# A change to a kernel

A Trainium2 kernel in raw Bass. Each change is traced through the code before it is run; then its result is given, and at the end why.

## The inputs

From the reference program:

~~~python
D_MODEL = 1024
BATCH = 1
SEQ = 512
DEPTH = 1
GRID_W = 64
CTX_LEN = 256
N_MIXERS = 2
N_CONV_LAYERS = (DEPTH + N_MIXERS - 1) // N_MIXERS
N_DELTA_LAYERS = DEPTH // N_MIXERS
CONV_WIDTH = 31
DN_HEADS = 8
DN_HEAD_DIM = D_MODEL // DN_HEADS
DN_SHORT_CONV = 5
DN_CHUNK = 64
N_DIRS = 2
DN_QKV = 3 * D_MODEL
DN_IN = 4 * D_MODEL + 2 * N_DIRS * DN_HEADS
FFN_HIDDEN = 4 * D_MODEL
EPS = 1e-6
DEPTH_2 = 2
N_DIFF_HEADS = 6
DIFF_HEAD_DIM = 64
DIFF_V_DIM = 2 * DIFF_HEAD_DIM
N_FOURIER_GROUPS = 4
FOURIER_GROUP_DIM = 64
ATTN_QK_W = N_DIFF_HEADS * 2 * DIFF_HEAD_DIM
ATTN_V_W = N_DIFF_HEADS * DIFF_V_DIM
FOURIER_W = N_FOURIER_GROUPS * FOURIER_GROUP_DIM
EVEN_IN_W = 2 * ATTN_QK_W + ATTN_V_W + FOURIER_W
EVEN_MIX_W = ATTN_V_W + FOURIER_W
CONV_K = 3
N_EXPERTS = 16
EC_CAPACITY_FACTOR = 2
D_EXPERT = 1024
ROPE_BASE = 10000.0
Q_BLOCK = 128
N_EVEN = (DEPTH_2 + 1) // 2
N_ODD = DEPTH_2 // 2
_drawn_inputs = setup_inputs
def setup_inputs(seed=0):
    out = dict(first_inputs(seed))
    for name, value in second_inputs(seed + 1).items():
        if name != "x":
            out[name + "_2"] = value
    return out
def setup_inputs(seed=0):
    import zlib
    import numpy as np
    out = dict(_drawn_inputs(seed))
    spreads = {}
    factors = {'norm1_g': 8.0,
     'norm2_g': 4.751,
     'conv_b_pw1': 8.0,
     'conv_b_dw': 6.403,
     'conv_ln_g': 8.0,
     'conv_ln_b': 8.0,
     'conv_b_pw2': 6.919,
     'norm_mix_2': 4.344,
     'norm_ffn_2': 5.709,
     'attn_q_norm_2': 8.0,
     'attn_k_norm_2': 8.0,
     'lam_q2_2': 3.125,
     'lam_k2_2': 2.686,
     'attn_subln_2': 8.0}
    for name, (base, spread) in spreads.items():
        noise = np.random.default_rng([zlib.crc32(name.encode()), seed]).standard_normal(out[name].shape)
        drawn = base * np.exp(spread * noise) if base else spread * noise
        out[name] = __import__('jax').numpy.asarray(drawn.astype(out[name].dtype))
    for name, factor in factors.items():
        out[name] = (out[name] * factor).astype(out[name].dtype)
    return out
~~~

## The kernel

This version passes the check below. Parts that the changes do not touch are left out, as marked.

~~~python
from contextlib import ExitStack
import numpy as np
import concourse.bass as bass
from concourse import mybir
F32 = mybir.dt.float32
ALU = mybir.AluOpType
ACT = mybir.ActivationFunctionType
AX = mybir.AxisListType
P = 128
D = 1024
DT = D // P
N = 512
# ... lines 13 to 16 left out
SEGS = 8
SEG = 64
TAPS = 31
PAD = TAPS // 2
SHIFTS = 4
ROUNDS = (TAPS + SHIFTS - 1) // SHIFTS
SEGP = SEG + SHIFTS * (ROUNDS - 1)
UREP = SHIFTS * SEGS * SEGP
HEADS = 6
HD = 64
QKW = HEADS * 2 * HD
E = 16
CAP = 2 * N // E
PAIRS = E // 2
# ... lines 31 to 39 stand in the diff
MOD_SUMS = {3: (3, 1), 4: (3, 2), 5: (4, 1), 6: (5, 1), 7: (6, 1), 8: (7, 1), 9: (8, 1)}
SUM_AFTER = {29: 3, 34: 4, 47: 5, 59: 6, 72: 7, 89: 8, 101: 9}
TURN_AFTER = {32: 3, 37: 4, 50: 5, 62: 6, 75: 7, 92: 8, 104: 9}
MLP_LOADS = [("w", 0), ("w", 1), ("mod", 0), ("mod", 1), ("w", 2), ("mod", 2), ("w", 3), ("mod", 3), ("w", 4), ("mod", 4),
# ... lines 44 to 51 left out
COL = {}
_at = 0
for _n, _w in (
    ("c", 8), ("c2", 8), ("cctx", 8), ("norm1_g", 8), ("norm2_g", 8), ("final_g", 8), ("b_pw1", 16), ("b_dw", 8),
# ... lines 56 to 66 stand in the diff
               ("iota", CAP), ("stack", 32), ("cos", NT * HD), ("sin", NT * HD), ("um", N)):
    KCOL[_n] = (_at, _w)
    _at += _w
KW = _at
K_FIRST = KCOL["upto"][0]
K_LAST = KCOL["um"][0]
def constants():
    k = np.zeros((P, KW), np.float32)
    def put(name, a):
        at, w = KCOL[name]
        k[:, at:at + w] = a
    put("ident", np.eye(P))
    put("ones_d", np.full((P, P), 1.0 / D))
# ... lines 80 to 101 left out
def block_kernel(nc, A, out):
# ... lines 103 to 108 left out
    def tiles(engines):
        t0 = len(tile_by)
        tile_by.extend(engines)
        return t0
    def add(src, release, slot=None):
        n = len(stream)
        stream.append((src, n % RING if slot is None else slot))
        owner_release.append(release)
        return n
    def add_mod(rnd):
        a, part = divmod(rnd, 3)
        return [add(mods[a][256 * b:256 * b + 256, 2048 * part:2048 * part + 2048].rearrange("(k p) n -> p k n", p=P),
                    ("mod_row", rnd + 1)) for b in range(4)]
    T_X = tiles(["dve"] * 8)
    T_V = tiles(["dve"])
    B_MOD = {0: add_mod(0)}
    T_PW1, T_CV, B_PW1 = {}, {}, {}
# ... lines 126 to 133 stand in the diff
    for b in range(4):
        B_PW1[b] = add([pw1_rows[:, :, 256 * b + D * (1 - m):256 * b + D * (1 - m) + 256] for m in range(2)],
                       ("tile_done", T_PW1[2 * b + 1] + 2))
    B_MOD[1] = add_mod(1)
    B_MOD[2] = add_mod(2)
    T_PW2 = tiles(["act"] * 8)
    B_PW2 = [add(blk(A["conv_w_pw2"][0], 0, b * N), ("tile_done", T_PW2 + 4 * b + 4)) for b in range(2)]
    T_W1, T_W2 = {}, {}
    for half in range(2):
        T_W1[half] = tiles(["dve", "act", "dve", "dve"] * 4)
        T_W2[half] = tiles(["dve"] * 8)
# ... lines 145 to 153 left out
                release = ("tile_done", T_W2[half] + 4 * nh + 3) if kq else ("w2_half", 2 * half + nh + 1)
# ... lines 155 to 222 left out
    with ExitStack() as ctx:
        def sb(name, shape, dt=F32):
            return ctx.enter_context(nc.sbuf_tensor(name, shape, dt))
        S = {}
# ... lines 227 to 229 left out
        psum = ctx.enter_context(nc.psum_tensor("psum", [P, 8, 512], F32))
        STAT, MISC = 6, 7
        SCATTER = (6, 7, 4)
        ring = sb("ring", [P, RING * BLK])
        xT = sb("xT", [P, DT, N])
# ... lines 235 to 241 stand in the diff
        modv = sb("modv", [P, 4, 48])
        gain = sb("gain", [P, 8, DT])
        gain1 = sb("gain1", [P, DT])
        sq = sb("sq", [P, 2, N])
        rms = sb("rms", [P, N])
        rstd = sb("rstd", [P, N])
        tmp = sb("tmp", [P, 2, N])
        eps = sb("eps", [P, 1])
        n_tok = sb("n_tok", [P, 2, NT])
        ntok = sb("ntok", [P, 48])
        one = sb("one", [P, 1])
        eps_v = sb("eps_v", [P, 1])
        gqk = sb("gqk", [P, 3])
        g_row = sb("g_row", [P, 2, HD])
        qk_ms = sb("qk_ms", [P, 15, 8])
        lam_in = sb("lam_in", [P, 4, HD])
# ... lines 258 to 265 left out
        def const(name):
            at, w = KCOL[name]
            return K[:, at:at + w]
# ... lines 269 to 295 left out
        vec_rows = carve(arena, 2 * UREP, 6, P)
        hT_flat = hT[:, :, :].rearrange("p a b -> p (a b)")
        x_tok = hT[:, :, :].rearrange("p a b -> p (a b)").rearrange("p (t d) -> p t d", t=NT)
        urep = [carve(arena, b * UREP, SHIFTS, SEGS, SEGP) for b in range(2)]
        cv = carve(arena, 2 * UREP, DT, N)
        taps = [buf[:, :, :].rearrange("p a b -> p (a b)").rearrange("p (g c i) -> p g c i", g=ROUNDS, c=SHIFTS)
                for buf in (sq, tmp)]
# ... lines 303 to 308 stand in the diff
        t3_h = t1[1]
        mlp_sum = [carve(ring, 6144 + 1024 * m, 4, H) for m in range(2)] + [carve(arena, 8192 + 1024 * m, 4, H) for m in range(2)]
        late_sq = [tmp[:, 0, :], tmp[:, 1, :], rstd[:, :]]
        um = carve(K, KCOL["um"][0], 2, H)
        u3 = carve(rstd, 0, 2, H)
        feature_w = carve(ntok, 0, DT, 2)
        x_ms, x_rms, x_inv = (carve(ntok, 16 + 8 * m, 2, NT) for m in range(3))
        c_ms, c_rms, c_inv = (ntok[:, 40 + 2 * m:42 + 2 * m] for m in range(3))
        x_sum = [carve(arena, 10240 + N * m, N) for m in range(2)]
        x_sq = [sq[:, 0, :], sq[:, 1, :], tmp[:, 0, :], tmp[:, 1, :], carve(arena, 11264, N), carve(arena, 11776, N)]
# ... lines 319 to 331 left out
        in_m1, in_u2 = carve(rms, 0, 2, H), carve(rstd, 0, 2, H)
# ... lines 333 to 368 left out
        for name in (
            "vec_in", "taps_in", "x_in", "ctx_in", "const_in", "const_rest", "small_in", "stored",
            "tile_done", "act_free", "dve_free", "act_link", "dve_link", "pool_link", "pads_zero",
            "tap_pad", "taps_ready", "c_silu", "mod_part", "w2_half", "mod_row",
# ... lines 373 to 385 stand in the diff
            "hsum_ready", "wsum_ready", "part_done", "m1_copied", "part_read", "conv3_done", "mixed_ready",
        ):
            sem(name)
        FREE = {"act": S["act_free"], "dve": S["dve_free"]}
        def emptied(t0):
            return lambda j: (FREE[tile_free[t0 + j][0]], tile_free[t0 + j][1])
# ... lines 392 to 421 left out
        TURNS = ([(4, [raw_x[0][:, N * t + P * h:N * t + P * h + P] for t in range(NT)], qT[:, h, :], None) for h in range(4)]
# ... lines 423 to 442 left out
        def rows(eng, dst, src, landing="vec_in"):
            eng.dma_start(dst, src).then_inc(S[landing], 16)
        block = ctx.enter_context(nc.Block())
        @block.sync
        def _(sp):
            def load(n):
# ... lines 449 to 452 left out
                if isinstance(src, list):
                    for m, dst in enumerate(slot_like(slot, src)):
                        sp.dma_start(dst, src[m]).then_inc(landed[slot], 16)
# ... lines 456 to 500 left out
                sp.wait_ge(S["tile_done"], (T_U[-1] if layer else T_WO + 4) + 4)
# ... lines 502 to 531 left out
            def load_taps():
                for g in range(ROUNDS):
                    n = min(SHIFTS, TAPS - SHIFTS * g)
                    rows(sp, vec_rows[32 * (g % 4):32 * (g % 4) + 32, 3 + g // 4, 0:32 * n]
# ... lines 536 to 542 stand in the diff
                for m, name in enumerate(("lam_q1_2", "lam_k1_2", "lam_q2_2", "lam_k2_2")):
                    sp.dma_start(lam_in[:, m, :], A[name][0].partition_broadcast(P)).then_inc(S["small_in"], 16)
                for m, name in enumerate(("attn_q_norm_2", "attn_k_norm_2")):
                    sp.dma_start(g_row[:, m, :], A[name][0].partition_broadcast(P)).then_inc(S["small_in"], 16)
# ... lines 547 to 576 left out
        def _(pool):
# ... lines 578 to 582 left out
            pool.memset(cpad[:, :, :], 0.0).then_inc(S["pads_zero"], 1)
            pool.memset(eps[:, :], EPS).then_inc(S["pads_zero"], 1)
            pool.memset(one[:, :], 1.0).then_inc(S["pads_zero"], 1)
            pool.memset(eps_v[:, :], EPS * P).then_inc(S["pads_zero"], 1)
            pool.memset(arena[:, 0:2 * UREP], 0.0).then_inc(S["pads_zero"], 1)
# ... lines 588 to 599 left out
            def sum_squares(n, heads=False):
                for j in range(1, SUMMED[n]):
                    g = DT * n + j - (DT - SUMMED[MIX1] if n > MIX1 else 0)
                    pool.wait_ge(S["sq_ready"], g + 1)
                    if j == 1:
# ... lines 605 to 609 left out
                        pool.tensor_tensor(rms[:, :], sq[:, 0, :], sq[:, 1, :], ALU.add).then_inc(S["sq_used"], 2)
                    else:
                        pool.tensor_tensor(rms[:, :], rms[:, :], sq[:, g % 2, :], ALU.add).then_inc(S["sq_used"], 1)
                    pool.wait_ge(S["sq_used"], g + 1)
            made = []
            def make_gain(n, v, part, g):
# ... lines 616 to 619 left out
                pool.tensor_tensor(gain[:, n, :], gain1[:, :], vecT[:, COL[g[0]] + g[1]:COL[g[0]] + g[1] + 8],
# ... lines 621 to 623 left out
            final_g = vecT[:, COL["final_g"]:COL["final_g"] + 8]
            pool.wait_ge(S["const_in"], 16)
            pool.tensor_copy(feature_w[:, :, 0], const("ones_d")[:, 0:DT]).then_inc(S["feature_w"], 1)
            pool.tensor_tensor(feature_w[:, :, 1], final_g, final_g, ALU.mult).then_inc(S["feature_w"], 1)
            pool.wait_ge(S["feature_w"], 2)
            pool.tensor_tensor(feature_w[:, :, 1], feature_w[:, :, 1], feature_w[:, :, 0], ALU.mult).then_inc(S["feature_w"], 1)
            stack = const("stack").unsqueeze(1).unsqueeze(1).to_broadcast([P, ROUNDS, SHIFTS, 32])
            w_dw = vecT[:, COL["w_dw"]:COL["w_dw"] + ROUNDS * 32].rearrange("p (g q) -> p g q", g=ROUNDS)
            pool.wait_ge(S["const_rest"], 16)
            for m, j in enumerate(PE_CONV):
# ... lines 634 to 640 stand in the diff
            mod_bias(1)
            mod_bias(2)
            made.append(len(made) + 1)
            pool.tensor_tensor(gain[:, 7, :], modv[:, 0, 16:24], vecT[:, COL["b_pw2"]:COL["b_pw2"] + 8], ALU.mult)\
# ... lines 645 to 660 left out
            pool.wait_ge(S["lam_sum"], 2)
            for layer in range(2):
                for m, v in enumerate((gain[:, ROUTE_GAIN[layer], :], modv[:, ROUTE_MOD[layer], 24:32])):
                    pool.tensor_copy(affine[:, 2 * layer + m, :, :], v.rearrange("p (h q) -> p h q", h=2))\
                        .then_inc(S["affine_in"], 1)
            for layer in range(2):
                g = gain[:, ROUTE_GAIN[layer], :].unsqueeze(2).to_broadcast([P, DT, E])
                pool.tensor_tensor(rw_gain[:, layer, :, :], rw[:, layer, :, :], g, ALU.mult).then_inc(S["router_gain"], 1)
            used = 0
            for m in range(1, 4):
                for c in range(2):
                    pool.wait_ge(S["x_sq"], 2 * m + c + 1)
                    if used >= 2:
                        pool.wait_ge(S["x_sq_used"], used - 1)
                    used += 1
                    pool.tensor_tensor(x_sum[c], x_sum[c], x_sq[2 * m - 2 + c], ALU.add).then_inc(S["x_sq_used"], 1)
            for m, lo in ((0, H), (1, 0)):
                for i in range(2):
                    for c in range(2):
                        pool.wait_ge(S["x_sq"], 9 + 2 * m + c)
                        pool.wait_ge(S["x_sq_used"], used - 1)
                        used += 1
                        pool.tensor_tensor(x_sum[c][:, lo:lo + H], x_sum[c][:, lo:lo + H],
                                           x_sq[2 * m + c][:, H * i:H * i + H], ALU.add).then_inc(S["x_sq_used"], 1)
            link(pool.tensor_scalar(g_row[:, 0, :], g_row[:, 0, :], HD ** -0.5, None, ALU.mult))
            pool.wait_ge(S["x_mlp"], 8)
            for m in range(2):
                pool.tensor_tensor(rope_cos[m], wave_cos, g_row[:, m, :].unsqueeze(1).to_broadcast([P, NT, HD]), ALU.mult)\
                    .then_inc(S["rope_tab"], 1)
                own, sin, g = (x.rearrange("p t (a b c) -> p t a b c", a=2, b=2) for x in
                               (rope_sin[m], wave_sin, g_row[:, m, :].unsqueeze(1).to_broadcast([P, NT, HD])))
                for b in range(2):
                    pool.tensor_tensor(own[:, :, :, b, :], sin[:, :, :, b, :], g[:, :, :, 1 - b, :], ALU.mult)\
                        .then_inc(S["rope_tab"], 1)
# ... lines 695 to 699 left out
        def _(act):
# ... lines 701 to 727 left out
            def root(n, width=N):
# ... lines 729 to 731 left out
                act.activation(rms[:, 0:width], psum[:, STAT, 0:width], ACT.Sqrt, bias=eps[:, 0:1])\
                    .then_inc(S["rms_ready"], 1)
# ... lines 734 to 737 left out
            def token_root(n):
# ... lines 739 to 742 left out
                act.activation(n_tok[:, 0, :], psum[:, STAT, 0:NT], ACT.Sqrt, bias=eps[:, 0:1])\
                    .then_inc(S["rms_ready"], 1)
# ... lines 745 to 749 left out
            def shift(n, dst, bias, func=ACT.Identity):
                for j in range(DT):
                    act.wait_ge(S["scaled"], DT * SCALES[n] + j + 1)
                    act.activation(dst[:, j, :], dst[:, j, :], func, bias=bias[:, j:j + 1]).then_inc(S["h_ready"], 1)
            def mod_row(s):
                act.wait_ge(S["mod_row"], s + 1)
                act.activation(mod_rows[:, :], psum[:, MISC, :], ACT.Copy, scale=1.0 if s < 3 else float(P))\
                    .then_inc(S["mod_row_sb"], 1)
# ... lines 758 to 764 left out
            act.wait_ge(S["pads_zero"], 5)
# ... lines 766 to 768 left out
            act.activation(cpad[:, :, 0:3], vecT[:, 0:24].rearrange("p (i k) -> p k i", i=3), ACT.Silu)\
                .then_inc(S["c_silu"], 1)
            mod_row(0)
# ... lines 772 to 774 left out
            def pw1(j):
                for m, dst in enumerate((glu_s, glu_a)):
                    t = T_PW1[j] + m
                    act.wait_ge(S["tile_done"], t + 1)
                    if j - 2 in PE_CONV:
                        act.wait_ge(S["u_ready"], PE_CONV.index(j - 2) + 1)
                    elif j >= 2:
                        act.wait_ge(S["u_own"], DVE_CONV.index(j - 2) + 1)
                    col = COL["b_pw1"] + (8 if m == 0 else 0) + j
                    act.activation(dst[:, j % 2, :], psum[:, t % 6, :], ACT.Sigmoid if m == 0 else ACT.Identity,
# ... lines 785 to 809 stand in the diff
            act.wait_ge(S["mean_done"], 1)
            act.activation(tmp[:, 0, :], psum[:, STAT, :], ACT.Copy).then_inc(S["mean_sb"], 1)
            squares(LN, cv, lambda j: (S["centered"], j + 1))
            root(LN)
            shift(LN, hT, vecT[:, COL["ln_b"]:COL["ln_b"] + 8], ACT.Silu)
            mod_row(2)
# ... lines 816 to 819 left out
                act.wait_ge(S["tile_done"], t + 1)
# ... lines 821 to 835 left out
            def m1_copy(unit, t, part):
# ... lines 837 to 839 left out
                act.activation(um, bank_pair(t + 1), ACT.Copy).then_inc(S["mlp_m1"], 1)
            def hid_square(dst, src, freed=None):
# ... lines 842 to 847 left out
                act.activation(dst, dst, ACT.Square).then_inc(S["hid_ready"], 1)
# ... lines 849 to 858 left out
                    act.wait_ge(S["tile_done"], t + 2)
# ... lines 860 to 873 left out
            def x_square(dst, tile, lo, n, weighted):
# ... lines 875 to 884 left out
                ins.then_inc(S["x_sq"], 1)
# ... lines 886 to 890 left out
            act.wait_ge(S["tile_done"], T_W1[1] + 16)
# ... lines 892 to 894 left out
            ins.then_inc(S["c_ms"], 1)
            act.wait_ge(S["c_ms"], 1)
            act.activation(c_rms, c_ms, ACT.Sqrt, scale=1.0 / D, bias=eps[:, 0:1]).then_inc(S["c_rms"], 1)
            act.wait_ge(S["x_mlp"], 2 * 3 + 1)
            act.wait_ge(S["x_sq_used"], 2)
# ... lines 900 to 902 left out
            act.wait_ge(S["x_sq_used"], 4)
            for c in range(2):
                x_square(x_sq[2 + c], 4, 0, 2, c)
            act.wait_ge(S["x_mlp"], 2 * 3 + 2)
            act.wait_ge(S["x_sq_used"], 6)
# ... lines 908 to 910 left out
            act.wait_ge(S["x_ms_sb"], 2)
            act.activation(x_rms, x_ms, ACT.Sqrt).then_inc(S["x_rms"], 1)
            shift(MIX0, hT, modv[:, 1, 0:8])
            for m in range(4):
                act.wait_ge(S["tile_done"], T_C + m + 1)
# ... lines 916 to 922 left out
            act.wait_ge(S["lam_sum"], 2)
            act.activation(lam[:, 2:4], lam[:, 0:2], ACT.Exp).then_inc(S["lam_exp"], 1)
            def qk_square(n, src):
                if n >= 2:
                    act.wait_ge(S["qk_ms"], n - 1)
                return act.activation(sq[:, n % 2, :], src, ACT.Square).then_inc(S["qk_sq"], 1)
            def qk_in(n, t):
                act.wait_ge(S["tile_done"], t + 1)
                act.activation(PIECES[n][1], psum[:, t % 6, :], ACT.Copy).then_inc(S["qk_raw"], 1)
                if n >= 2:
                    act.wait_ge(S["qk_ms"], n - 1)
                act.activation(sq[:, n % 2, :], psum[:, t % 6, :], ACT.Square).then_inc(FREE["act"], 1)
            def qk_root(m):
                lo, hi = BATCHES[m]
                act.wait_ge(S["qk_ms"], hi)
                act.activation(qk_ms[:, lo:hi, :], qk_ms[:, lo:hi, :], ACT.Sqrt, scale=1.0 / HD, bias=eps[:, 0:1])\
                    .then_inc(S["qk_root"], 1)
            def turned_out(n):
                roped, parts, dst, g = TURNS[n]
                act.wait_ge(S["qk_turned"], n + 1)
                src = psum[:, 6 + n % 2, :]
                if g is None:
                    act.activation(dst, src, ACT.Copy).then_inc(S["qk_done"], 1)
                else:
                    act.activation(dst, src.rearrange("p (h n) -> p h n", h=2), ACT.Identity, scale=gqk[:, 1:2])\
                        .then_inc(S["qk_done"], 1)
            def in_copy(b):
                u, t = b - 1, T_IU[b]
                act.wait_ge(S["in_part"], 3 * u + 1)
                if u:
                    act.wait_ge(*emptied(T_IU[b - 1])(0))
                act.activation(in_m1, bank_pair(t + 1), ACT.Copy).then_inc(S["in_m1"], 1)
            def in_squares(b, n, turns):
                u, t = b - 1, T_IU[b]
                in_copy(b)
                act.wait_ge(S["in_read"], 2 * u + 2)
# ... lines 959 to 985 left out
            for t in range(CT):
                act.wait_ge(S["tile_done"], T_IC[3] + t + 1)
                act.activation(vtok[:, NT + t, 0:N], psum[:, (T_IC[3] + t) % 6, :], ACT.Copy).then_inc(FREE["act"], 1)
# ... lines 989 to 991 left out
            act.wait_ge(S["tile_done"], T_IU[3] + 2)
            act.activation(vtok[:, 0:2, 0:H], bank_pair(T_IU[3] + 1), ACT.Copy).then_inc(FREE["act"], 1)
# ... lines 994 to 998 left out
                        act.wait_ge(S["tile_done"], T_F1 + 3)
# ... lines 1000 to 1002 left out
                    act.wait_ge(S["tile_done"], t + 1)
# ... lines 1004 to 1053 left out
            def logit_parts(layer):
# ... lines 1055 to 1067 left out
                    act.wait_ge(S["tile_done"], t + 1)
# ... lines 1069 to 1115 left out
            for u, (part, half) in enumerate(UNITS):
# ... lines 1117 to 1120 left out
                act.activation(m1_sb, bank_pair(t + 1), ACT.Copy).then_inc(S["m1_copied"], 1)
                if part == 1:
                    act.wait_ge(S["tile_done"], t + 2)
                    if half:
                        act.wait_ge(S["conv3_done"], 1)
                    act.activation(zpad[:, 0:2, 1:1 + H], bank_pair(t + 1), ACT.Copy).then_inc(FREE["act"], 1)
# ... lines 1127 to 1132 left out
        def _(pe):
# ... lines 1134 to 1146 left out
            def turn_tile(t, parts, ready=None):
                bank = begin(t)
                if ready is not None:
                    pe.wait_ge(*ready)
                for m, (src, p) in enumerate(parts):
                    w = src.shape[-1]
                    ins = pe.transpose(bank[0:w, m * P:m * P + p], src, ident[0:p, 0:p])
                ins.then_inc(S["tile_done"], 1)
            def norm_stat(n, width=N, js=range(DT)):
                for j in js:
                    if n and j == 0:
                        pe.wait_ge(S["rms_ready"], n)
# ... lines 1159 to 1168 left out
            def token_stat(n, part):
                g = DT * n + DT - 1 - (DT - SUMMED[MIX1] if n > MIX1 else 0)
                if part == 0:
                    pe.wait_ge(S["rms_ready"], n)
# ... lines 1173 to 1177 left out
            def late_stat():
                pe.wait_ge(S["rms_ready"], MIX1)
# ... lines 1180 to 1183 left out
                token_sums(rms[:, :], False, True).then_inc(S["n_ms"], 1)
# ... lines 1185 to 1192 left out
            def raw_logits(layer, js):
                if js[0] == 0:
                    pe.wait_ge(S["router_gain"], layer + 1)
# ... lines 1196 to 1202 left out
                if js[-1] == DT - 2:
                    ins.then_inc(S["logit_parts"], 1)
            def join_logits(layer, part):
                t = T_LG[layer]
                if part == 0:
                    begin(t)
                    pe.wait_ge(S["logit_parts_sb"], layer + 1)
# ... lines 1210 to 1220 left out
                    ins.then_inc(S["tile_done"], 1)
# ... lines 1222 to 1231 left out
            def x_widen(which):
# ... lines 1233 to 1236 left out
                ins.then_inc(S["x_wide"], 1)
            def router_shift(layer):
# ... lines 1239 to 1244 left out
                if layer == 0:
                    ins.then_inc(S["router_shift"], 1)
                    return
                pe.wait_ge(S["affine_in"], 4)
# ... lines 1249 to 1253 left out
                ins.then_inc(S["router_shift"], 1)
            def mod_gemv(rnd):
                if rnd == 0:
                    pe.wait_ge(S["c_silu"], 1)
                else:
                    pe.wait_ge(S["mod_raw_ready"], rnd)
                for k in range(DT):
                    if k % 2 == 0:
                        w = arrived(pe, B_MOD[rnd][k // 2])
                    for q in range(4):
                        ins = pe.matmul(psum[32 * q:32 * q + 32, MISC, :], cpad[:, k, :], w[:, k % 2, q * N:(q + 1) * N],
                                        start=k == 0, stop=k == DT - 1, skip_group_check=True)
                ins.then_inc(S["mod_row"], 1)
            def mod_sum(s):
# ... lines 1268 to 1273 left out
                ins.then_inc(S["mod_row"], 1)
# ... lines 1275 to 1283 left out
            for j in range(DT):
                turn_tile(T_X + j, [(x_tok[:, t, j * P:(j + 1) * P], P) for t in range(NT)])
            norm_stat(NORM1)
            pe.wait_ge(S["vec_in"], 16 * N_VEC)
            turn_tile(T_V, [(vec_rows[0:VEC_ROWS[g], g, :], VEC_ROWS[g]) for g in (0, 1)])
            mod_gemv(0)
            mod_turn(0)
            def pw1(j):
                w = arrived(pe, B_PW1[j // 2])
                for m in range(2):
                    t = T_PW1[j] + m
                    begin(t)
                    dense(t, w[m], (j % 2) * P, lambda k: hT[:, k, :], DT,
                          ready=("h_ready", 0) if j == 0 and m == 0 else None).then_inc(S["tile_done"], 1)
            def conv(j):
                t, m = T_CV[j], PE_CONV.index(j)
# ... lines 1300 to 1307 stand in the diff
                                        u[:, c, :, SHIFTS * g:SHIFTS * g + SEG], start=g == 0, stop=g == ROUNDS - 1,
                                        skip_group_check=True)
                ins.then_inc(S["tile_done"], 1)
            def conv_mean(j):
                if j in PE_CONV:
# ... lines 1313 to 1339 stand in the diff
            mod_gemv(2)
            for j in range(DT):
                if j == 1:
# ... lines 1343 to 1351 left out
            def product(t, w, src, first=False, ready=None):
                for i in range(2):
                    for k in range(4):
                        if ready is not None and i == 0:
# ... lines 1356 to 1381 left out
                product(t, s2, t2[0], True).then_inc(S["tile_done"], 1)
# ... lines 1383 to 1390 left out
                product(t + 1, w_quarter(slot, 1, 0), hT[:, 4:8, 0:H]).then_inc(S["tile_done"], 1)
# ... lines 1392 to 1395 left out
                product(t + 2, w_quarter(slot, 1, 1), t4[0]).then_inc(S["tile_done"], 1)
                after(at + 5)
                pe.wait_ge(S["mlp_read"], 2 * unit + 2)
                product(t + 3, s4, hT[:, 4:8, H:N]).then_inc(S["tile_done"], 1)
# ... lines 1400 to 1425 left out
                        ins.then_inc(S["tile_done"], 1)
# ... lines 1427 to 1439 left out
                        ins.then_inc(S["tile_done"], 1)
# ... lines 1441 to 1445 left out
                    product(t + 2, w_quarter(slots[kq], 1, 1), t4[kq]).then_inc(S["tile_done" if kq else "w2_half"], 1)
# ... lines 1447 to 1449 left out
                    product(t + 3, sums[kq][2], hid_quarter(kq, 1, 1)).then_inc(S["tile_done" if kq else "mlp_part"], 1)
# ... lines 1451 to 1456 left out
            pe.wait_ge(S["x_sq_used"], 14)
            pe.wait_ge(S["rms_ready"], NORM2 + 1)
            for c in range(2):
                x_stat(x_sum[c], None, range(NT), c)
            pe.wait_ge(S["feature_w"], 3)
            pe.wait_ge(S["x_sq"], 13)
            for i in range(2):
                x_stat(x_sq[4][:, H * i:H * i + H], 6 + i, (0, 1), 0)
            pe.wait_ge(S["x_sq"], 14)
            for i in range(2):
                ins = x_stat(x_sq[5][:, H * i:H * i + H], 4 + i, (2, 3), 0, i == 1)
            ins.then_inc(S["x_ms"], 1)
            pe.wait_ge(S["ctx_scaled"], CT)
            for m in range(4):
# ... lines 1471 to 1475 left out
                ins.then_inc(S["tile_done"], 1)
                if m == 1:
                    pe.wait_ge(S["x_inv"], 1)
                    x_widen(0)
            def turn_head(n):
                roped, parts, dst, g = TURNS[n]
                pe.wait_ge(S["qk_roped"], roped)
                if n >= 2:
                    pe.wait_ge(S["qk_done"], n - 1)
# ... lines 1485 to 1488 left out
                ins.then_inc(S["qk_turned"], 1)
# ... lines 1490 to 1507 left out
                        by_tokens(t + m, own, w).then_inc(S["tile_done"], 1)
                if b == 1:
                    ins.then_inc(S["tile_done"], 1)
# ... lines 1511 to 1516 left out
            def in_unit(b, turns):
# ... lines 1518 to 1520 left out
                in_product(t + 1, hT[:, 0:4, 0:H], w_quarter(slot, 0, 0), True).then_inc(S["in_part"], 1)
                begin(t + 3)
                if u == 0:
                    pe.wait_ge(S["in_hsum"], 4)
                pe.wait_ge(S["in_wsum"], 4 * u + 1)
                in_product(t + 3, in_h[0], s1, True).then_inc(S["in_part"], 1)
                begin(t)
                pe.wait_ge(S["in_wsum"], 4 * u + 2)
                in_product(t, in_h[1], s2, True).then_inc(S["tile_done"], 1)
# ... lines 1530 to 1535 left out
                in_product(t + 1, hT[:, 4:8, 0:H], w_quarter(slot, 1, 0)).then_inc(S["tile_done"], 1)
# ... lines 1537 to 1539 left out
                in_product(t + 2, in_h[3], w_quarter(slot, 1, 1)).then_inc(S["tile_done"], 1)
# ... lines 1541 to 1543 left out
                in_product(t + 3, hT[:, 4:8, H:N], s4).then_inc(S["tile_done"], 1)
# ... lines 1545 to 1552 left out
                ins.then_inc(S["tile_done"], 1)
# ... lines 1554 to 1557 left out
                ins.then_inc(S["tile_done"], 1)
# ... lines 1559 to 1565 left out
                ins.then_inc(S["tile_done"], 1)
# ... lines 1567 to 1569 left out
                by_tokens(T_Q + tt, hT[:, :, tt * P:(tt + 1) * P], w).then_inc(S["tile_done"], 1)
# ... lines 1571 to 1586 left out
                ins.then_inc(S["tile_done"], 1)
# ... lines 1588 to 1601 left out
                ins.then_inc(S["tile_done"], 1)
# ... lines 1603 to 1655 left out
                    ins.then_inc(S["tile_done"], 1)
# ... lines 1657 to 1722 left out
                ins.then_inc(S["tile_done"], 1)
            def experts(layer):
# ... lines 1725 to 1784 left out
                def gather(n, half):
                    pe.wait_ge(S["hot_ready"], n + 1)
                    pe.wait_ge(S["acc_added"], 8 * n + 1 if n is first else 8 * n - 7)
# ... lines 1788 to 1874 left out
                product(t, wsum[(3 * u + 1) % 4], hsum2, True).then_inc(S["tile_done"], 1)
# ... lines 1876 to 1882 left out
                product(t + 1, w_quarter(slot, 1, 0), hT[:, 4:8, 0:H]).then_inc(S["tile_done"], 1)
# ... lines 1884 to 1886 left out
                product(t + 2, w_quarter(slot, 1, 1), hsum4).then_inc(S["tile_done"], 1)
                pe.wait_ge(S["wsum_ready"], 4 * u + 4)
                pe.wait_ge(S["part_read"], 2 * u + 2)
                product(t + 3, wsum[(3 * u + 2) % 4], hT[:, 4:8, H:N]).then_inc(S["tile_done"], 1)
# ... lines 1891 to 1895 left out
                      ready=mixed_at if j == 0 else None).then_inc(S["tile_done"], 1)
# ... lines 1897 to 1911 left out
        def _(dve):
# ... lines 1913 to 1917 left out
            def scale(n, src, dst, gains, width=N, made=0):
                if n:
                    dve.wait_ge(S["scaled"], DT * SCALES[n])
                dve.wait_ge(S["rms_ready"], n + 1)
# ... lines 1922 to 1928 left out
            def token_inverse(n):
                dve.wait_ge(S["rms_ready"], n + 1)
# ... lines 1931 to 1956 left out
            def vec(name, off=0):
                return vecT[:, COL[name] + off:COL[name] + off + 8]
            def add_to_x(t, g, j):
                dve.wait_ge(S["tile_done"], t + 1)
                dve.scalar_tensor_tensor(out=xT[:, j, :], in0=psum[:, t % 6, :], scalar=g[:, j:j + 1],
                                         in1=xT[:, j, :], op0=ALU.mult, op1=ALU.add).then_inc(FREE["dve"], 1)
            dve.memset(vec_rows[96:128, 4, 96:128], 0.0).then_inc(S["tap_pad"], 1)
# ... lines 1964 to 1966 left out
                dve.wait_ge(S["tile_done"], T_X + j + 1)
                dve.tensor_copy(xT[:, j, :], psum[:, (T_X + j) % 6, :]).then_inc(FREE["dve"], 1)
            dve.wait_ge(S["tile_done"], T_V + 1)
            dve.tensor_copy(vecT[:, 0:P + VEC_ROWS[1]], psum[:, T_V % 6, 0:P + VEC_ROWS[1]]).then_inc(FREE["dve"], 1)
            dve.wait_ge(*emptied(T_V)(0))
            dve.tensor_copy(gqk[:, 1:2], vecT[:, COL["k_g"]:COL["k_g"] + 1])
            link(dve.tensor_scalar(gqk[:, 2:3], vecT[:, COL["subln"]:COL["subln"] + 1], 1.0 - LAM_INIT, None, ALU.mult))
# ... lines 1974 to 1993 stand in the diff
                                       glu_s[:, j % 2, :].rearrange("p (s w) -> p s w", s=SEGS), ALU.mult))
                acc = cv[:, j, :].rearrange("p (s w) -> p s w", s=SEGS)
                for k in range(TAPS):
                    at = COL[f"w_own{m}"] + k
                    w, u = vecT[:, at:at + 1], upad[:, :, k:k + SEG]
                    if k == 0:
                        ins = dve.tensor_scalar(acc, u, w, vecT[:, COL["b_dw"] + j:COL["b_dw"] + j + 1], ALU.mult,
# ... lines 2001 to 2025 stand in the diff
            dve.wait_ge(S["centered"], DT)
            scale(LN, cv, hT, vec("ln_g"))
            for j in range(DT):
                dve.wait_ge(FREE["act"], tile_free[T_PW2 + j][1])
                dve.tensor_tensor(xT[:, j, :], xT[:, j, :], tmp[:, j % 2, :], ALU.add).then_inc(S["x_pw2"], 1)
                if j == 5:
                    dve.wait_ge(S["mod_row"], 3)
# ... lines 2033 to 2039 left out
            for m in range(2):
                dve.tensor_tensor_reduce(out=lam_pr[:, :], in0=lam_in[:, 2 * m, :], in1=lam_in[:, 2 * m + 1, :],
                                         scale=1.0, scalar=0.0, op0=ALU.mult, op1=ALU.add,
                                         accum_out=lam[:, m:m + 1]).then_inc(S["lam_sum"], 1)
                dve.wait_ge(S["lam_sum"], m + 1)
            def mod_step(x):
# ... lines 2046 to 2052 left out
                if k == 0:
                    if x == 0:
                        dve.wait_ge(S["sq_used"], DT * NORM2 + DT)
                    if s > 4 and q == 0:
                        dve.wait_ge(S["mod_row"], s - 1)
# ... lines 2058 to 2112 left out
                dve.wait_ge(S["tile_done"], t + 1)
# ... lines 2114 to 2132 left out
                dve.wait_ge(S["tile_done"], t + 3)
                dve.tensor_tensor(hid[:, 4 * v + 2:4 * v + 4, 0:H], um, bank_pair(t + 2), ALU.add).then_inc(FREE["dve"], 1)
                mod_steps(7 if unit == 0 else 2)
                dve.wait_ge(S["tile_done"], t + 4)
                dve.tensor_tensor(hid[:, 4 * v:4 * v + 2, H:N], um, bank_pair(t + 3), ALU.add).then_inc(FREE["dve"], 1)
            def w2_outputs(half, nh):
# ... lines 2139 to 2157 left out
                dve.wait_ge(S["tile_done"], t + 1)
# ... lines 2159 to 2174 left out
                dve.wait_ge(S["tile_done"], t + 2)
# ... lines 2176 to 2178 left out
                dve.wait_ge(S["tile_done"], t + 3)
# ... lines 2180 to 2184 left out
                if (half, nh) == (1, 1):
                    dve.wait_ge(S["c_rms"], 1)
                    dve.reciprocal(c_inv, c_rms).then_inc(S["c_inv"], 1)
                    dve.wait_ge(S["c_inv"], 1)
                    for t_ in range(CT):
                        dve.tensor_scalar(ctx_tok[:, t_, :], ctx_tok[:, t_, :], c_inv[:, t_:t_ + 1], None, ALU.mult)\
                            .then_inc(S["ctx_scaled"], 1)
# ... lines 2192 to 2197 left out
                dve.wait_ge(S["tile_done"], t + 4)
# ... lines 2199 to 2205 left out
            dve.wait_ge(S["x_ms"], 1)
            dve.tensor_scalar(x_ms[:, 1, :], means[:, 0, :], EPS, None, ALU.add).then_inc(S["x_ms_sb"], 1)
            dve.wait_ge(S["x_ms_sb"], 1)
            dve.scalar_tensor_tensor(out=x_ms[:, 0, :], in0=x_ms[:, 1, :], scalar=eps[:, 0:1], in1=means[:, 1, :],
                                     op0=ALU.mult, op1=ALU.add).then_inc(S["x_ms_sb"], 1)
            dve.wait_ge(S["x_rms"], 1)
            dve.reciprocal(x_inv, x_rms).then_inc(S["x_inv"], 1)
            dve.wait_ge(S["gains"], 9)
            dve.wait_ge(S["x_wide"], 1)
# ... lines 2215 to 2224 left out
                dve.tensor_tensor(s1, w_quarter(slot, 0, 1), w_quarter(slot, 1, 1), ALU.add).then_inc(S["in_wsum"], 1)
                dve.wait_ge(S["in_wsum"], 4 * u + 1)
                dve.tensor_tensor(s2, s1, w_quarter(slot, 0, 0), ALU.subtract).then_inc(S["in_wsum"], 1)
                dve.wait_ge(S["in_wsum"], 4 * u + 2)
                dve.tensor_tensor(s4, w_quarter(slot, 1, 0), s2, ALU.subtract).then_inc(S["in_wsum"], 1)
            def in_w_difference(b):
                u, slot = b - 1, stream[B_IN[b]][1]
                dve.wait_ge(S["tile_done"], T_IU[b])
# ... lines 2233 to 2237 left out
                dve.tensor_tensor(in_h[0], b12, b11, ALU.subtract).then_inc(S["in_hsum"], 1)
                dve.wait_ge(S["h_ready"], DT * BIASED[MIX0] + DT)
                dve.wait_ge(S["in_hsum"], 1)
                dve.tensor_tensor(in_h[1], b22, in_h[0], ALU.subtract).then_inc(S["in_hsum"], 1)
                dve.tensor_tensor(in_h[2], b22, b12, ALU.subtract).then_inc(S["in_hsum"], 1)
                dve.wait_ge(S["in_hsum"], 2)
                dve.tensor_tensor(in_h[3], b21, in_h[1], ALU.subtract).then_inc(S["in_hsum"], 1)
# ... lines 2245 to 2263 left out
                        dve.tensor_tensor(x, x, inv, ALU.mult).then_inc(S["qk_roped"], 1)
# ... lines 2265 to 2278 left out
                    dve.tensor_tensor(raw, turn_c, turn_s, ALU.add).then_inc(S["qk_roped"], 1)
# ... lines 2280 to 2286 left out
                dve.wait_ge(S["tile_done"], t + 1)
# ... lines 2288 to 2291 left out
                dve.tensor_tensor(in_u3, in_u2, bank_pair(t + 2), ALU.add).then_inc(S["in_read"], 1)
                dve.wait_ge(S["in_read"], 2 * u + 1)
                dve.tensor_tensor(out(1, 1), in_u3, bank_pair(t + 3), ALU.add).then_inc(S["in_read"], 1)
                if b < 3:
                    in_w_sums(b + 1)
                dve.wait_ge(S["tile_done"], t + 3)
# ... lines 2298 to 2303 left out
                dve.wait_ge(S["tile_done"], t + 4)
# ... lines 2305 to 2333 left out
                    dve.wait_ge(S["tile_done"], t + 1)
                    dve.tensor_copy(fT[:, i, :], psum[:, t % 6, :]).then_inc(S["f_folded"], 1)
# ... lines 2336 to 2647 left out
~~~

## The check

Each version is built for the chip and then run in the instruction-level simulator with its race detector on. The run must end, and the outputs must be finite and agree with the reference within bounds. A version can fail by a data race, a semaphore race, a deadlock, NaN or inf, wrong values, a read of memory that it has not written, or a refusal by the build. The simulator fills memory that was never written with NaN and refuses most reads of bytes that still belong to an earlier tile. The race detector takes semaphore waits and drains, with what follows from them, as order. Queue order serves between TensorE's matmuls and transposes, except in the row-tile case below; on another engine it does not order a compute instruction's write after an earlier compute instruction's read, whatever the distance. It also counts as data races, when nothing orders them, two engines on one PSUM bank and 32-partition quadrant, reads included; two matmuls from different row tiles of one tiling mode into one bank and quadrant; and two Pool instructions in which different Q7 cores both read or both write the same 16 partitions, the cores being counted from each operand's start partition. A wait on an engine's compute instruction covers its earlier compute instructions. Most reads of SBUF or PSUM bytes last written under another tensor's name are refused, padding included.

## Change 1, to the kernel above

~~~diff
--- before.py
+++ after.py
@@ -31,9 +31,10 @@
 H = N // 2
 EPS = 1e-6
 N_VEC = 21
-N_TAPS = 12
-PE_CONV = (0, 2, 4, 6, 7)
-DVE_CONV = (1, 3, 5)
+N_TAPS = 13
+PE_CONV = (2, 4, 6, 7)
+DVE_CONV = (0, 1, 3, 5)
+MEANS = (0, 2, 1, 4, 3, 6, 5, 7)
 UPAD = SEG + TAPS - 1
 LAM_INIT = 0.2
 RING = 6
@@ -56,11 +57,11 @@
     ("ln_g", 8), ("ln_b", 8), ("b_pw2", 8), ("mix_g", 16), ("ffn_g", 16),
     ("b_mod0", 48), ("b_mod1", 48), ("w_conv3", 24), ("q_g", 1), ("k_g", 1), ("subln", 1), ("to_next_row", 5),
     ("b_mod2", 48), ("w_own0", TAPS), ("w_own1", TAPS), ("to_next_block", 18),
-    ("w_dw", ROUNDS * 32), ("w_own2", TAPS),
+    ("w_dw", ROUNDS * 32), ("w_own2", TAPS), ("w_own3", TAPS),
 ):
     COL[_n] = _at
     _at += _w
-VEC_ROWS = [128, 123, 48 + 2 * TAPS, 128, 128, TAPS]
+VEC_ROWS = [128, 123, 48 + 2 * TAPS, 128, 128, 2 * TAPS]
 KCOL = {}
 _at = 0
 for _n, _w in (("ident", 128), ("ones_d", 128), ("ones_v", 128), ("upto", 128), ("dft_d", 256),
@@ -126,8 +127,8 @@
     for j in range(DT):
         T_PW1[j] = tiles(["act"] * 2)
         if j == 0:
-            T_TAPS = tiles(["dve"])
-        if j % 2:
+            T_TAPS = tiles(["dve"] * 2)
+        if j % 2 and j > 1:
             T_CV[j - 1] = tiles(["act"])
     T_CV[DT - 1] = tiles(["act"])
     pw1_rows = A["conv_w_pw1"][0].rearrange("(k p) n -> p k n", p=P)
@@ -235,7 +236,7 @@
         hT = sb("hT", [P, DT, N])
         arena = sb("arena", [P, 12288])
         K = sb("K", [P, KW])
-        vecT = sb("vecT", [P, 5 * P + TAPS])
+        vecT = sb("vecT", [P, 5 * P + 2 * TAPS])
         cpad = sb("cpad", [P, DT, 32])
         mod_rows = sb("mod_rows", [P, N])
         mod_raw = sb("mod_raw", [P, 9, 2, 16])
@@ -303,6 +304,7 @@
         upad = carve(arena, 2 * UREP + (DT - 1) * N, SEGS, UPAD)
         glu_a = carve(arena, 10240, 2, N)
         glu_s = carve(arena, 11264, 2, N)
+        glu_out = [rms[:, :], rstd[:, :]]
         hid = carve(arena, 0, 16, N)
         ctx_tok = carve(ring, 0, CT, D)
         t1, t2, t4 = ([carve(ring, 2048 * m + 1024 * kq, 4, H) for kq in range(2)] for m in range(3))
@@ -373,13 +375,13 @@
             "mod_row_sb", "mod_turned", "mod_raw_ready", "mod_ready",
             "sq_ready", "sq_used", "rms_ready", "scaled", "h_ready",
             "n_ms", "n_inv", "n_wide", "half_scaled", "half_ready", "late_sq",
-            "u_base", "u_ready", "u_spread", "u_own", "conv_done", "mean_done", "mean_sb", "centered",
+            "u_ready", "u_spread", "u_own", "conv_done", "mean_done", "mean_sb", "centered",
             "x_pw2", "gains", "hid_ready", "mlp_wsum", "mlp_wsum4", "mlp_tsum", "mlp_part", "mlp_m1", "mlp_read",
-            "x_mlp", "rope_tab", "f_folded", "feature_w", "x_sq", "x_sq_used", "x_ms", "x_ms_sb", "x_rms", "x_inv", "x_wide", "x_scaled", "c_ms", "c_rms", "c_inv", "ctx_scaled", "ctx_ready", "lam_sum", "lam_exp",
-            "in_hsum", "in_wsum", "in_part", "in_m1", "in_read", "qk_raw", "qk_sq", "qk_ms", "qk_root", "qk_inv", "qk_scaled", "qk_turn", "qk_roped", "qk_turned", "qk_done",
+            "x_mlp", "rope_tab", "f_folded", "feature_w", "x_sq", "x_sq_used", "x_ms", "x_ms_sb", "x_rms", "x_inv", "x_wide", "x_scaled", "c_ms", "c_rms", "c_inv", "ctx_scaled", "lam_sum", "lam_exp",
+            "in_hsum", "in_wsum", "in_part", "in_m1", "in_read", "qk_raw", "qk_sq", "qk_ms", "qk_root", "qk_inv", "qk_roped", "qk_turned", "qk_done",
             "scores", "score_half", "neg_max", "probs", "attn_ready", "attn_turned", "aT_sb", "pv_done", "o_in", "o_eps", "o_ms",
             "o_rms", "o_inv", "o_scaled", "o_turned", "o_ready",
-            "router_gain", "affine_in", "router_shift", "logit_parts", "logit_parts_sb", "shift_sb", "logits_ready", "soft_exp", "aff_ready", "pos_ready", "left_ready", "left_turned", "chosen",
+            "router_gain", "affine_in", "router_shift", "logit_parts", "logit_parts_sb", "shift_sb", "logits_ready", "soft_exp", "aff_ready", "left_ready", "left_turned", "chosen",
             "hot_ready", "gsel_ready", "gathered", "xs_act", "xs_dve", "gselT_done", "gselT_sb",
             "gate_half", "up_half", "down_half", "down_first", "down_second", "gate_done", "up_done", "down_done", "sil_ready", "a_ready", "aT_done", "aT_act", "aT_dve",
             "y_act", "y_dve", "scattered", "acc_added",
@@ -536,7 +538,8 @@
                          .rearrange("q (k i) -> q k i", k=n),
                          A["conv_w_dw"][0][SHIFTS * g:SHIFTS * g + n].rearrange("k (q i) -> q k i", i=32), "taps_in")
                 for m, j in enumerate(DVE_CONV):
-                    dst = vec_rows[0:TAPS, 5, :] if m == 2 else vec_rows[48 + TAPS * m:48 + TAPS * (m + 1), 2, :]
+                    at, g = (48 + TAPS * m, 2) if m < 2 else (TAPS * (m - 2), 5)
+                    dst = vec_rows[at:at + TAPS, g, :]
                     rows(sp, dst, A["conv_w_dw"][0][:, j * P:(j + 1) * P], "taps_in")
                 rows(sp, vec_rows[0:48, 2, :], A["ada_b_2"][1].rearrange("(r p) -> r p", p=P), "taps_in")
             def load_small():
@@ -634,7 +637,7 @@
                 if m >= 2:
                     pool.wait_ge(S["tile_done"], T_CV[PE_CONV[m - 2]] + 1)
                 elif m == 0:
-                    pool.wait_ge(*emptied(T_TAPS)(0))
+                    pool.wait_ge(*emptied(T_TAPS)(1))
                     pool.wait_ge(S["sq_used"], DT)
                 w = w_dw[:, :, SHIFTS * j:SHIFTS * j + SHIFTS].unsqueeze(3).to_broadcast([P, ROUNDS, SHIFTS, 32])
                 pool.tensor_tensor(taps[m % 2], stack, w, ALU.mult).then_inc(S["taps_ready"], 1)
@@ -785,25 +788,29 @@
                                    bias=vecT[:, col:col + 1]).then_inc(FREE["act"], 1)
             def spread(m):
                 u = urep[m % 2]
-                act.wait_ge(S["u_base"], m + 1)
-                for r in (2, 3):
+                act.wait_ge(S["u_ready"], m + 1)
+                if m >= 2:
+                    act.wait_ge(S["tile_done"], T_CV[PE_CONV[m - 2]] + 1)
+                for r in range(SHIFTS):
                     for c in range(SHIFTS):
-                        ins = act.activation(u[32 * r:32 * r + 32, c, :, PAD - r:PAD - r + SEG],
-                                             u[0:32, c, :, PAD:PAD + SEG], ACT.Copy)
-                ins.then_inc(S["u_spread"], 1)
+                        act.dma_start(u[32 * r:32 * r + 32, c, :, PAD - r:PAD - r + SEG],
+                                      glu_out[m % 2][32 * c:32 * c + 32, :].rearrange("p (s w) -> p s w", s=SEGS))\
+                            .then_inc(S["u_spread"], 16)
             def conv_out(j):
                 t = T_CV[j]
                 act.wait_ge(S["tile_done"], t + 1)
                 act.activation(cv[:, j, :], psum[:, t % 6, :], ACT.Identity,
                                bias=vecT[:, COL["b_dw"] + j:COL["b_dw"] + j + 1]).then_inc(FREE["act"], 1)
-            for m in range(4):
-                pw1(2 * m)
+            pw1(0)
+            pw1(1)
+            for m in range(3):
+                pw1(2 * m + 2)
                 spread(m)
-                pw1(2 * m + 1)
-                conv_out(2 * m)
-                if m == 3:
-                    spread(4)
-            mod_row(1)
+                pw1(2 * m + 3)
+                if m == 2:
+                    spread(3)
+                    mod_row(1)
+                conv_out(2 * m + 2)
             act.wait_ge(S["conv_done"], len(DVE_CONV))
             conv_out(DT - 1)
             mod_turned(1)
@@ -1300,8 +1307,7 @@
                 u = urep[m % 2]
                 bank = begin(t).rearrange("p (s w) -> p s w", s=SEGS)
                 pe.wait_ge(S["taps_ready"], m + 1)
-                pe.wait_ge(S["u_ready"], m + 1)
-                pe.wait_ge(S["u_spread"], m + 1)
+                pe.wait_ge(S["u_spread"], 16 * SHIFTS * SHIFTS * (m + 1))
                 for g in range(ROUNDS):
                     for c in range(SHIFTS):
                         ins = pe.matmul(bank[32 * c:32 * c + 32, :, :], taps[m % 2][:, g, c, :],
@@ -1313,27 +1319,33 @@
                     pe.wait_ge(*emptied(T_CV[j])(0))
                 else:
                     pe.wait_ge(S["conv_done"], DVE_CONV.index(j) + 1)
-                return pe.matmul(psum[:, STAT, :], const("ones_d"), cv[:, j, :], start=j == 0, stop=j == DT - 1)
-            for m in range(4):
-                pw1(2 * m)
-                if m == 0:
-                    pe.wait_ge(S["taps_in"], 16 * N_TAPS)
-                    pe.wait_ge(S["tap_pad"], 1)
-                    turn_tile(T_TAPS, [(vec_rows[0:VEC_ROWS[g], g, :], VEC_ROWS[g]) for g in range(2, 6)])
-                if m == 2:
-                    pe.wait_ge(S["rms_ready"], 1)
-                if m >= 2:
-                    conv_mean(2 * m - 3)
-                pw1(2 * m + 1)
-                conv(2 * m)
-                if m == 3:
-                    mod_gemv(1)
-                if m:
-                    conv_mean(2 * m - 2)
-            conv_mean(5)
+                return pe.matmul(psum[:, STAT, :], const("ones_d"), cv[:, j, :], start=j == MEANS[0], stop=j == MEANS[-1])
+            pw1(0)
+            pe.wait_ge(S["taps_in"], 16 * N_TAPS)
+            pe.wait_ge(S["tap_pad"], 1)
+            for m in range(2):
+                turn_tile(T_TAPS + m, [(vec_rows[0:VEC_ROWS[g], g, :], VEC_ROWS[g]) for g in (2 + 2 * m, 3 + 2 * m)])
+            pw1(1)
+            pw1(2)
+            pw1(3)
+            conv(2)
+            pw1(4)
+            pe.wait_ge(S["rms_ready"], 1)
+            conv_mean(0)
+            conv_mean(2)
+            pw1(5)
+            conv(4)
+            pw1(6)
+            conv_mean(1)
+            conv_mean(4)
+            pw1(7)
+            conv_mean(3)
+            mod_gemv(1)
+            conv(6)
             conv(7)
             mod_turn(1)
             conv_mean(6)
+            conv_mean(5)
             conv_mean(7).then_inc(S["mean_done"], 1)
             pe.wait_ge(S["mean_sb"], 1)
             norm_stat(LN)
@@ -1974,20 +1986,14 @@
             scale(NORM1, xT, hT, gain[:, 0, :], made=1)
             def glu(j):
                 m = PE_CONV.index(j)
-                u = urep[m % 2]
                 dve.wait_ge(*emptied(T_PW1[j])(1))
                 if m >= 2:
-                    dve.wait_ge(S["tile_done"], T_CV[PE_CONV[m - 2]] + 1)
-                elif m == 0:
-                    dve.wait_ge(S["pads_zero"], 5)
-                for r in (0, 1):
-                    for c in range(SHIFTS):
-                        a, s = (x[32 * c:32 * c + 32, j % 2, :].rearrange("p (s w) -> p s w", s=SEGS)
-                                for x in (glu_a, glu_s))
-                        ins = dve.tensor_tensor(u[32 * r:32 * r + 32, c, :, PAD - r:PAD - r + SEG], a, s, ALU.mult)
-                    ins.then_inc(S["u_ready" if r else "u_base"], 1)
-            def own_conv(j):
+                    dve.wait_ge(S["u_spread"], 16 * SHIFTS * SHIFTS * (m - 1))
+                dve.tensor_tensor(glu_out[m % 2], glu_a[:, j % 2, :], glu_s[:, j % 2, :], ALU.mult).then_inc(S["u_ready"], 1)
+            def own_conv(j, between=None):
                 m = DVE_CONV.index(j)
+                if m:
+                    dve.wait_ge(S["conv_done"], m)
                 dve.wait_ge(*emptied(T_PW1[j])(1))
                 link(dve.tensor_tensor(upad[:, :, PAD:PAD + SEG],
                                        glu_a[:, j % 2, :].rearrange("p (s w) -> p s w", s=SEGS),
@@ -2001,25 +2007,31 @@
                                                 ALU.add).then_inc(S["u_own"], 1)
                         dve.wait_ge(S["u_own"], m + 1)
                     else:
+                        if between is not None and k == TAPS // 2:
+                            glu(between)
                         ins = dve.scalar_tensor_tensor(out=acc, in0=u, scalar=w, in1=acc, op0=ALU.mult, op1=ALU.add)
                         if k < TAPS - 1:
                             link(ins)
                 ins.then_inc(S["conv_done"], 1)
-            dve.wait_ge(S["tile_done"], T_TAPS + 1)
             for g in range(2, 6):
-                w = VEC_ROWS[g]
-                ins = dve.tensor_copy(vecT[:, g * P:g * P + w], psum[:, T_TAPS % 6, (g - 2) * P:(g - 2) * P + w])
-                if g < 5:
+                w, t = VEC_ROWS[g], T_TAPS + g // 2 - 1
+                dve.wait_ge(S["tile_done"], t + 1)
+                ins = dve.tensor_copy(vecT[:, g * P:g * P + w], psum[:, t % 6, g % 2 * P:g % 2 * P + w])
+                if g % 2:
+                    ins.then_inc(FREE["dve"], 1)
+                else:
                     link(ins)
-            ins.then_inc(FREE["dve"], 1)
-            dve.wait_ge(*emptied(T_TAPS)(0))
+            dve.wait_ge(*emptied(T_TAPS)(1))
             link(dve.memset(upad[:, :, 0:PAD], 0.0))
             link(dve.memset(upad[:, :, PAD + SEG:UPAD], 0.0))
-            for j in range(DT):
-                if j in PE_CONV:
-                    glu(j)
-                else:
-                    own_conv(j)
+            dve.wait_ge(S["pads_zero"], 5)
+            own_conv(0)
+            glu(2)
+            own_conv(1)
+            glu(4)
+            own_conv(3)
+            own_conv(5, 6)
+            glu(7)
             dve.wait_ge(S["mean_sb"], 1)
             for j in range(DT):
                 dve.tensor_tensor(cv[:, j, :], cv[:, j, :], tmp[:, 0, :], ALU.subtract).then_inc(S["centered"], 1)
~~~

### Trace

1. The hunks in order.
 - Constants: `N_TAPS` 13, `PE_CONV` (2,4,6,7), `DVE_CONV` (0,1,3,5), new `MEANS`.
 - Columns: adds `w_own3`; `VEC_ROWS[5]` becomes 62.
 - Tiles: two `T_TAPS` tiles, no conv tile after j=1.
 - `vecT` widens to 702; new `glu_out` over `rms` and `rstd`.
 - Semaphores: `u_base` and four other names go.
 - Tap loads: `w_own2` and `w_own3` go to group 5.
 - Pool: first taps wait on the second tap tile.
 - ACT: `spread` becomes 16 DMAs on `u_spread`; new order of work.
 - PE: `conv` no longer waits on `u_ready`; means and convs are reordered.
 - DVE: `glu` writes `glu_out`; `own_conv` gains `between`; tap copies and job order change.

2. Columns and taps. `w_dw` starts at 384, fills groups 3 and 4, so `w_own2` is at 640 and `w_own3` at 671, ending at 702. This equals 5*128+62. For m=2 and 3 the rows are 0:31 and 31:62 of group 5, the same columns. DMAs on `taps_in`: 8 rounds + 4 + 1 = 13. The count agrees.

3. Tile numbers. T_X 0-7, T_V 8, PW1[0] 9-10, T_TAPS 11-12, PW1[1] 13-14, PW1[2] 15-16, PW1[3] 17-18, CV[2] 19, PW1[4] 20-21, PW1[5] 22-23, CV[4] 24, PW1[6] 25-26, PW1[7] 27-28, CV[6] 29, CV[7] 30. PE issues exactly this order, with `conv(6)` and `conv(7)` last. ACT releases in the same order, so `FREE["act"]` counts line up.

4. Tap copies. Groups 2,3 read bank 11%6=5 at columns 0 and 128; groups 4,5 read bank 0. `FREE["dve"]` rises at g=3 and g=5, once per tile. `w_own*` and `w_dw` are in `vecT` before `emptied(T_TAPS)(1)` passes. The two transposed parts match `g % 2 * P`.

5. Does `own_conv(0)` overwrite `vec_rows`? UREP = 4*8*92 = 2944, so `vec_rows` is arena 5888-6656, and `cv[0]` is 5888-6400. DVE waited `tile_done` 13 first, and PE had read every group by then. Closed. `upad` is 9472-10224 and overlaps `cv[7]`; ACT waits `conv_done` 4 before `conv_out(7)`. The glu pairs start at 10240, clear of it.

6. Reuse of `glu_a`/`glu_s`. ACT `pw1(2)` waits `u_own` 1, `pw1(3)` 2, `pw1(4)` `u_ready` 1, `pw1(5)` `u_own` 3, `pw1(6)` `u_ready` 2, `pw1(7)` `u_own` 4. Each is raised after the product of job j-2 was read. `upad` reuse: `if m: dve.wait_ge(S["conv_done"], m)` covers it.

7. Could the new order deadlock? DVE: conv 0, glu 2, conv 1, glu 4, conv 3, conv 5 with glu 6 at k=15, glu 7. `pw1(7)` on ACT needs `u_own` 4, raised at k=0 of conv 5. Spread(2) needs `u_ready` 3, raised by glu(6), which needs tiles 25-26 emptied; ACT empties these before spread(2). Glu(7) needs `pw1(7)`, emptied before spread(3). PE's `conv_mean(3)` needs `conv_done` 3, which depends on nothing later. No cycle appears.

8. `glu_out` over `rms` and `rstd`. NORM1's readers finished before `h_ready` reached 8, and `pw1` needs those, so the wait on emptied PW1[2] orders them. Later LN writes of `rms` come after `mean_done`, hence after `conv(7)` waited `u_spread` 1024, the total. Closed.

9. `urep` zeros. ACT has the line `act.wait_ge(S["pads_zero"], 5)` before. Rows of `urep[0]` are rewritten by spread(2) after `tile_done` of CV[2], those of `urep[1]` by spread(3) after CV[4]. Shapes are [32,8,64] on both sides, partitions come from dim 0, and an ACT DMA between SBUF regions is legal.

10. `u_spread` counts. Each spread issues 16 DMAs of 16, 256 in all; PE waits 256, 512, 768, 1024. Is each threshold met only by its own spread? Spread(1) is issued after `conv_out(2)`, which waited for `conv(2)`, which waited 256. Spread(2) is issued after `conv_out(4)`, which waited for `conv(4)`, which waited 512. Both are closed, and `glu(6)` at 256 and `glu(7)` at 512 are too.

11. Between spread(2) and spread(3), ACT does only `pw1(7)`: tiles 27-28 and `u_own` 4. PE reaches those tiles before `conv(6)`, with no wait for 768. Spread(3) then waits `u_ready` 4, raised by glu(7), which waits only 512, and `tile_done` of CV[4], also old. No chain says that spread(2) has landed when spread(3) is issued.

12. So up to 32 DMAs may add to `u_spread` while PE stands at `pe.wait_ge(S["u_spread"], 768)` for `conv(6)`. Fifteen DMAs of spread(2) and one of spread(3) also give 768, with a block of `urep[0]` not landed. Both spreads run on the ACT queue. The Trainium skill's DMA page says completion is not FIFO per issuing engine, and that two DMAs in flight on one semaphore let the later one's increments fill the earlier one's count. Queue order does not close this.

13. Does timing hide it? About fifteen taps of `own_conv(5)` lie between glu(6) and glu(7), so spread(2) would normally have landed and values should be right. That is duration, not order; the detector takes only waits and drains.

14. Means. `MEANS` starts at 0 and ends at 7; PE issues 0,2,1,4,3,6,5,7, each after its `conv_done` or emptied wait. The group opens after `rms_ready` 1. `mod_gemv(1)` uses bank 7 and the means bank 6. ACT does `mod_row(1)` before `conv_out(6)`; PE does the gemv before `conv(6)`. Consistent.

15. Removed names such as `ctx_ready` and `pos_ready`: no printed line uses them; remaining parts are left out.

16. Weighing: numbering, columns and values hold. The one fault is the threshold 768 on `u_spread`, reachable by increments of spread(2) or spread(3). It exists in the ordering graph on every schedule. The forecast is a report of a semaphore race there, ahead of any data race on `urep[0]`.

Verdict before the run: it fails with a semaphore race (chance of passing: 25 in 100).

### Result

The version failed with a semaphore race.

~~~text
SemaphoreRace: PE (I-2403) waits for semaphore $144 u_spread >= 768, which can be met by Activation (I-847) (incremented it to 528), Activation (I-848) (incremented it to 544), Activation (I-849) (incremented it to 560), Activation (I-850) (incremented it to 576), Activation (I-851) (incremented it to 592), Activation (I-852) (incremented it to 608), Activation (I-853) (incremented it to 624), Activation (I-854) (incremented it to 640), Activation (I-855) (incremented it to 656), Activation (I-856) (incremented it to 672), Activation (I-857) (incremented it to 688), Activation (I-858) (incremented it to 704), Activation (I-859) (incremented it to 720), Activation (I-860) (incremented it to 736), Activation (I-861) (incremented it to 752), Activation (I-862) (incremented it to 768) and also by Activation (I-855) (incremented it to 656), Activation (I-856) (incremented it to 672), Activati
~~~

## Trying a fix

Steps 11 and 12 found it: PE's I-2403 is the `conv(6)` wait on `u_spread` for 768; I-847 to I-862 are 16 ACT DMAs, and the message is cut in its second list. The repair must make `spread(3)` follow all of `spread(2)`, best in `spread` itself.

~~~diff
--- before.py
+++ after.py
@@ -792,4 +792,5 @@
                 if m >= 2:
                     act.wait_ge(S["tile_done"], T_CV[PE_CONV[m - 2]] + 1)
+                    act.wait_ge(S["u_spread"], 16 * SHIFTS * SHIFTS * m)
                 for r in range(SHIFTS):
                     for c in range(SHIFTS):
~~~

ACT waits for 512 before `spread(2)` and for 768 before `spread(3)`, so the last 16 DMAs follow every increment that PE's wait for 768 counts. The earlier thresholds are already closed by the convolution chain. Each new wait needs only DMAs issued before it, so no deadlock appears. No count or space changes. What remains is a fault that the first report hid, in the reordered work or in left-out lines. Chance of passing: 85 in 100.

The patched version passed the check.

The run confirms that ordering `spread(3)` after 768 closes the race; it passed in the simulator and was not run on a chip. The patch cures the fault. At `spread(2)` the new wait for 512 is redundant, as step 10 shows. What is given up is the overlap of the DMAs of `spread(2)` and `spread(3)`, and ACT stands at the wait meanwhile. Raising the wait of `glu(7)` to 768 would be another place. Making `spread(3)` follow `spread(2)` is not the only repair: a separate semaphore for each of the two `urep` buffers, with the waits counted to match, would also close the race and leave the two rounds free to overlap. The raised wait of `glu(7)` was not run.

## Why change 1 failed

The rule stands in the Trainium skill's DMA page: in-flight DMAs sharing a semaphore can fill each other's count, and stale reads from this were observed on trn2. Before the change `spread` used ACT copies, and only the last raised `u_spread`, by 1, so nothing could mix parts of two rounds.

On a chip `conv(6)` could read blocks of `urep[0]` left from `spread(0)`. The taps of `own_conv(5)` between the two rounds make that unlikely; not run.

The trace in hindsight. The forecast was right. Steps 10 to 12 decided it, and they hold: a convolution separates the earlier rounds, and none separates the last two. The pass of the patched version settles, for the simulator, the doubts on tile order, deadlock, `glu_out`, `MEANS` and the removed names, all unchanged there. Step 15 leaned partly on left-out lines. Step 13's view that the values would normally be right was not run.

To carry over. When copies become DMAs that share one counting semaphore, check for each threshold that the next round's first DMA is issued only after something waited for the previous round's full count, or give rounds that may be in flight together their own semaphores. Here reordering removed the conv between the last two rounds, and issue order on the same queue did not replace it.
